# A change to a kernel

A Trainium2 kernel in raw Bass. Each change is traced through the code before it is run; then its result is given, and at the end why.

## The inputs

From the reference program:

~~~python
D_MODEL = 1024
BATCH = 1
SEQ = 1024
DEPTH = 1
GRID_W = 64
CTX_LEN = 256
HY_WIDTH = D_MODEL // 4
NA_HEAD_DIM = 64
NA_WIDTH = D_MODEL // 2
NA_HEADS = NA_WIDTH // NA_HEAD_DIM
LRU_WIDTH = D_MODEL // 4
LRU_BLOCKS = 4
MIX_WIDTH = HY_WIDTH + NA_WIDTH + LRU_WIDTH
IN_WIDTH = 3 * HY_WIDTH + 3 * NA_WIDTH + 2 * LRU_WIDTH
HY_ORDER = 2
HY_SHORT_CONV = 3
HY_BANDS = 16
HY_EMB = 2 * HY_BANDS + 1
HY_FILTER_HIDDEN = 64
HY_FAST_DECAY = 0.3
HY_SLOW_DECAY = 1.5
HY_DECAY_TARGET = 1e-2
NA_WIN_ROWS = 8
NA_WIN_COLS = 16
NA_COL_BLOCK = 16
NA_KEY_COLS = 32
LRU_CONV = 4
LRU_C = 8.0
D_FF = -(-8 * D_MODEL // (3 * 256)) * 256
RMS_EPS = 1e-6
NEG_INF = -1e30
kernel_name = 'hybrid_hyena_natten_rglru_diffusion_block'
~~~

The reference program's inputs, by name, type and shape:

~~~text
x: float32 [1, 1024, 1024]
c: float32 [1, 1024]
ctx: float32 [1, 256, 1024]
c_ctx: float32 [1024]
ada_w: float32 [1, 1024, 6144]
ada_b: float32 [1, 6144]
g_mix_pre: float32 [1, 1024]
g_mix_post: float32 [1, 1024]
g_ffn_pre: float32 [1, 1024]
g_ffn_post: float32 [1, 1024]
w_in: float32 [1, 1024, 2816]
w_out: float32 [1, 1024, 1024]
hy_conv_w: float32 [1, 3, 768]
hy_conv_b: float32 [1, 768]
hy_f_w1: float32 [1, 33, 64]
hy_f_b1: float32 [1, 64]
hy_f_w2: float32 [1, 64, 64]
hy_f_b2: float32 [1, 64]
hy_f_w3: float32 [1, 64, 1024]
hy_f_freq: float32 [1, 2, 64]
hy_bias: float32 [1, 2, 256]
na_rpb: float32 [1, 8, 15, 31]
lru_conv_w: float32 [1, 4, 256]
lru_conv_b: float32 [1, 256]
lru_wa: float32 [1, 2, 4, 64, 64]
lru_ba: float32 [1, 2, 256]
lru_wi: float32 [1, 2, 4, 64, 64]
lru_bi: float32 [1, 2, 256]
lru_lam: float32 [1, 2, 256]
ffn_w_gu: float32 [1, 1024, 5632]
ffn_w_down: float32 [1, 2816, 1024]
~~~

## The kernel

This version passes the check below. Parts that the changes do not touch are left out, as marked.

~~~python
import math
from contextlib import ExitStack
import numpy as np
import concourse.bass as bass
from concourse import mybir
F32 = mybir.dt.float32
F32R = mybir.dt.float32r
ALU = mybir.AluOpType
ACT = mybir.ActivationFunctionType
AX = mybir.AxisListType.X
ds = bass.ds
P = 128
D = 1024
SEQ = 1024
CTX = 256
KT = D // P
HALF = 512
GRID_W = 64
# ... lines 19 to 24 left out
FT = FF // P
ALL = CTX + SEQ
NEG = -1e30
EPS = 1e-6
# ... lines 29 to 31 left out
J_OUT, J_PRE = 0, 16
# ... lines 33 to 42 left out
TURNS = ((0, 2), (2, 6), (6, 10))
RESTS_POOL = ((0, 1, 2), (0, 1, 2), (0, 2))
# ... lines 45 to 51 stand in the diff
def lat_jobs():
    out = [(fi, *THIRDS[c]) for c in range(3) for fi in range(2)]
# ... lines 54 to 57 left out
FIRST = [min(j for j, job in enumerate(JOBS) if job[0] == fi) for fi in range(len(FEATS))]
LAST = [max(j for j, job in enumerate(JOBS) if job[0] == fi) for fi in range(len(FEATS))]
# ... lines 60 to 94 left out
    for rb, kind, _ in TABLES:
# ... lines 96 to 125 left out
    for kind, (rb, cols, local_first) in enumerate(TABLES):
# ... lines 127 to 129 left out
BLOCKS_Q = blocks()
# ... lines 131 to 135 left out
def program(nc, A, out):
    ctx = ExitStack()
    with ctx:
        base = 16512
        def at(name, off, shape, dt=F32):
            return nc.alloc_sbuf_tensor_at(name, [P] + list(shape), dt, offset=base + off)
        def sem(name):
            return ctx.enter_context(nc.semaphore(name))
        P_HY, P_Q, P_KV, P_XG, H_, S_, SM = 24576, 49152, 65536, 116736, 124928, 157696, 206848
        arena = nc.alloc_sbuf_tensor("arena", [P, 212832 // 4], F32)
        raw = at("raw", 0, [2, D])
        w_hi = at("w_hi", 8192, [2, D], F32R)
        w_lo = at("w_lo", 16384, [2, D], F32R)
# ... lines 149 to 183 left out
        dec = at("dec", S_ + 40960, [KT, HY])
        xin = [at(f"xin{r}", a, [D]) for r, a in enumerate((90112, 94208, 98304, 102400, 114688, 118784))]
        late_tiles = [at("late0", H_ + 30720, [2, ALL]), at("late1", H_ + 71680, [2, ALL])]
        def xin_all(n):
            return late_tiles[n - 8][:, :, 6 * P:10 * P] if n >= 8 else xin[n % 6][:].rearrange("p (a c) -> p a c", a=2)
# ... lines 189 to 195 stand in the diff
        l_i = [at("l_i0", P_KV + 5120, [ALL]), at("l_i1", V_ + 15360, [ALL])]
        l_a = [at("l_a0", P_KV + 10240, [ALL]), at("l_a1", P_Q, [ALL])]
# ... lines 198 to 202 left out
        fx = at("fx", P_HY, [90, HY])
# ... lines 204 to 214 left out
        tb = [at("tb0", S_ + 36864, [T_COLS]), at("tb1", V_, [T_COLS])]
        vtm = at("vtm", S_, [4, 18, P])
        ada1 = at("ada1x", V_ + 10752, [2, D])
        pr = at("pr", P_KV + 40960, [2, 2, 640])
        pT = at("pT", P_HY + 8192, [2, 2, 5, P])
        zpad = at("zpad", H_ + 26624, [BIAS_R * BIAS_C])
        x1h = [at("x1a", S_, [KT, HALF]), at("x1b", S_ + 16384, [KT, HALF])]
        yo = [at("yo0", H_, [KT, HALF]), at("yo1", P_KV + 16384, [KT, HALF])]
# ... lines 223 to 243 stand in the diff
        u1 = at("u1", S_ + 32768, [KT, HALF])
        sq1 = at("sq1", P_KV, [KT, HALF])
        T_OFF = (40960, 57344, 73728, 24576, 90112)
        t_hi = [at(f"t_hi{r}", a, [4, HALF], F32R) for r, a in enumerate(T_OFF)]
        t_lo = [at(f"t_lo{r}", a + 8192, [4, HALF], F32R) for r, a in enumerate(T_OFF)]
        tsum = at("tsum", 106496, [2, 4, HALF])
        st1 = at("st1", S_, [2, HALF])
        st2 = at("st2", S_ + 4096, [2, HALF])
        whi = [at(f"whi{r}", S_ + 8192 + 2048 * r if r < 4 else S_, [HALF], F32R) for r in range(NP)]
# ... lines 253 to 259 left out
        c22 = at("c22", S_ + 2048, [HALF])
        th0 = at("th0", H_ + 12288, [HALF])
        th1 = at("th1", H_ + 14336, [HALF])
        ab = [at("ab0", H_ + 16384, [HALF]), at("ab1", H_ + 18432, [HALF])]
        a0f = at("a0f", H_ + 20480, [2, HALF])
# ... lines 265 to 271 stand in the diff
            n = -(-n // 32) * 32
            t = at(name, so[0], shape)
# ... lines 274 to 276 left out
        ident = small("ident", [P])
        ones = small("ones", [P])
# ... lines 279 to 289 left out
        gffn = small("gffn", [KT])
        dsh = small("dsh", [4])
        ssq = small("ssq", [10])
        rx = small("rx", [10])
# ... lines 294 to 296 left out
        var4 = small("var4", [4])
        vcol = small("vcol", [4])
        rcol = small("rcol", [4])
        rstd4 = small("rstd4", [4])
# ... lines 301 to 303 left out
        ps = ctx.enter_context(nc.psum_tensor("ps", [P, 8, 512], F32))
        raw_ld = [sem("raw_ld0"), sem("raw_ld1")]
        hi_done, lo_done, job_done, acc_free = sem("hi_done"), sem("lo_done"), sem("job_done"), sem("acc_free")
# ... lines 307 to 325 left out
        achain = sem("achain")
        cols_ps, cols_ok = sem("cols_ps"), sem("cols_ok")
        silt_ok, sil_ok, silp_ok = sem("silt_ok"), sem("sil_ok"), sem("silp_ok")
        f_ps, f_arg, f_sin = sem("f_ps"), sem("f_arg"), sem("f_sin")
        k_ps, k_abs, k_eo, k_fix, kc_ok = [sem(n) for n in ("k_ps", "k_abs", "k_eo", "k_fix", "kc_ok")]
        amix_ok = sem("amix_ok")
        x_sq, x_rs, x_sqrt, x_n, x_tp, x_mod, x_hi, x_lo = [sem("x_" + n) for n in ("sq", "rs", "sqrt", "n", "tp", "mod", "hi", "lo")]
        lw_ld, l_conv, l_gp, l_gate, l_dve, l_act, l_done, lam_a, lam_d = [
            sem(n) for n in ("lw_ld", "l_conv", "l_gp", "l_gate", "l_dve", "l_act", "l_done", "lam_a", "lam_d")]
        c_ok, c_tp, c_ev, z_ok, z_tp, z_ev = [sem(n) for n in ("c_ok", "c_tp", "c_ev", "z_ok", "z_tp", "z_ev")]
        mask_ld, rz_ok, rz_ld, rp_ld, rs_ld, v_tp, v_ev, kl_ok, t_ok, qk_done, mx_ok, exp_ok, t_done, pt_a, pv_done, ot_free, modp, tz_ok = [
            sem(n) for n in ("mask_ld", "rz_ok", "rz_ld", "rp_ld", "rs_ld", "v_tp", "v_ev", "kl_ok", "t_ok", "qk_done",
                             "mx_ok", "exp_ok", "t_done", "pt_a", "pv_done", "ot_free", "modp", "tz_ok")]
        g_ld = [sem("g_ld0"), sem("g_ld1")]
# ... lines 340 to 349 stand in the diff
        pc_ld, PC_LD0 = g_ld, 256
        a_out, A_OUT0 = lraw_ld, 176
# ... lines 352 to 354 left out
        cg_out, CG_OUT0 = ada_ld, 256
        p1_ps, P1_PS0 = ljob, 54
        p1_ev, P1_EV0 = lhi, 22
# ... lines 358 to 362 left out
        x1_out, X1_OUT0 = par_ld, 272
        x1_ld, X1_LD0 = flt_ld, 32
# ... lines 365 to 368 left out
        m_ev, M_EV0 = c_ok, 6
        gate_ok, GATE_OK0 = c_ev, 6
        a_ok, A_OK0 = tz_ok, 2
        a0_hi, A0_HI0 = e_hi, 8
        a0_lo, A0_LO0 = e_lod, 3
        a1_hi, A1_HI0 = l_gate, 24
        a1_lo, A1_LO0 = x_lod, 8
        y0_ps, Y0_PS0 = i2_ps, 8
        y0_d, Y0_D0 = l_done, 4
        y0_a, Y0_A0 = l_act, 10
        p1_d = nc.dram_tensor("p1_d", (FT, P, HALF), F32, kind="Internal").ap()
# ... lines 380 to 387 stand in the diff
        w_gu = A["ffn_w_gu"][0].rearrange("(k p) n -> p k n", p=P)
        w_dn = A["ffn_w_down"][0].rearrange("(k p) n -> p k n", p=P)
# ... lines 390 to 405 left out
        HS = [slice(0, HALF), slice(HALF, SEQ)]
# ... lines 407 to 409 left out
        def lat_pieces(j):
# ... lines 411 to 424 left out
            row, end = max(a - CTX, 0) // GRID_W, (z - CTX) // GRID_W
            while row < end:
                g, r = row // 4, row % 4
                n = min(4 - r, end - row)
                x0 = CTX + row * GRID_W - a
# ... lines 430 to 436 stand in the diff
            bank = ps[:, 4 + g % 4, :]
            if g < 16:
# ... lines 439 to 454 left out
        def _(sp):
# ... lines 456 to 472 left out
            sp.dma_start(ones[:], A["ones"]).then_inc(par_ld, 16)
            def raw_dma(b, J, src, nk=KT, first=False):
                if not first:
                    sp.wait_ge(lo_done, J - 1)
                sp.dma_start(raw[:, b, 0:nk * P].rearrange("p (k n) -> p k n", n=P), src).then_inc(raw_ld[b], 16)
            def phase(J0, pairs, src, begin=1):
                with sp.Fori(begin, pairs) as i:
                    for b in range(2):
                        raw_dma(b, i * 2 + (J0 + b), src(i, b))
            def pair0(J0, src):
# ... lines 483 to 489 stand in the diff
                sp.dma_start(dst[:, q, :].rearrange("p (k n) -> p k n", n=P), src).then_inc(landed[q], 16)
            def lat_raw(fi):
# ... lines 492 to 494 left out
                sp.dma_start(raw[:, fi % 2, :].rearrange("p (k n) -> p k n", n=P), w_in[:, :, f * P:(f + 1) * P]).then_inc(lraw_ld[fi % 2], 16)
            sp.dma_start(hrow[0:1, :], A["hy_bias"].rearrange("a o c -> a (o c)")).then_inc(par_ld, 16)
            def k_raw(n):
                if n >= 2:
                    sp.wait_ge(klo, n - 1)
                sp.dma_start(raw[:, n % 2, :], A["ktab"][:, n * SEQ:(n + 1) * SEQ]).then_inc(kraw_ld[n % 2], 16)
# ... lines 501 to 566 left out
            def fft_filter(o):
                for j in range(RAD):
                    dst = kf1[:, j] if o else kf0[0][:, j] if j < 6 else kf0[1][:, j - 6]
# ... lines 570 to 615 left out
            for q in range(4):
                sp.dma_start(xr2[0][:, q, :], x_tok[q * P:(q + 1) * P, :]).then_inc(xr_ld, 16)
            phase(J_OUT, 4, src_o, 2)
            pair0(J_OUT + 8, src_o)
            sp.wait_ge(m_lo, 15)
            for q in range(4):
                sp.dma_start(xr2[1][:, q, :], x_tok[(4 + q) * P:(5 + q) * P, :]).then_inc(xr_ld, 16)
            phase(J_OUT + 8, 4, src_o)
            def gate_dma(f):
# ... lines 625 to 631 stand in the diff
            def cg_store(f):
                sp.wait_ge(c_eva, C_EVA0 + f + 1)
                sp.dma_start(cg_d[f], st2[:, f % 2, :]).then_inc(cg_out[f % 2], 16)
# ... lines 635 to 658 left out
            def act0_dma(i):
                if i >= 2:
                    sp.wait_ge(a0_lo, A0_LO0 + i - 1)
                sp.wait_ge(a_out[0], A_OUT0 + 16 * (i + 1))
                sp.dma_start(a0f[:, i % 2, :], act_d[0, i]).then_inc(a0_ld[i % 2], 16)
            def act1_dma(i):
                if i < 4:
                    sp.wait_ge(a_ok, A_OK0 + 2 * FT)
                else:
                    sp.wait_ge(a1_lo, A1_LO0 + i - 3)
                sp.wait_ge(a_out[1], A_OUT0 + 16 * (i + 1))
                sp.dma_start(a1f[:, i % 4, :], act_d[1, i]).then_inc(a1_ld[i % 4], 16)
            gate_dma(0)
            gate_dma(1)
            sp.wait_ge(n_x1, KT)
            sp.dma_start(x1_d, x1h[0][:].rearrange("p k n -> p (k n)")).then_inc(x1_out, 16)
            for f in range(FT):
                if f >= 2:
# ... lines 677 to 684 stand in the diff
            cg_store(FT - 2)
# ... lines 686 to 688 left out
            for u in range(FT):
                if 1 <= u < FT - 1:
                    first_dma(u + 1)
                if u + 2 < FT:
# ... lines 693 to 698 stand in the diff
                    act0_dma(2)
                act_store(u, 0)
# ... lines 701 to 730 stand in the diff
                act.wait_ge(raw_ld[b], half * 16 + 16)
                if not isinstance(J, int) or J >= 2:
                    act.wait_ge(job_done, J - 1)
                act.activation(w_hi[:, b, :], raw[:, b, :], ACT.Copy).then_inc(hi_done, 1)
# ... lines 735 to 737 left out
            def mean_square(n):
                place = SQUARES.index(n)
# ... lines 740 to 800 left out
            def head_of(J):
                split(J, J // 2, J % 2)
# ... lines 803 to 966 left out
            for g in VALUES_ACT:
                act.wait_ge(v_tp, g + 1)
                dst, src = value_tiles(g)
                act.activation(dst, src, ACT.Copy).then_inc(v_ev, 1)
            for n in range(33):
                if n < 32:
                    kind = BLOCKS_Q[n % 8][2]
                    L = BLOCKS_Q[n % 8][3] + CTX
                    for e in range(2):
# ... lines 976 to 978 left out
                        if n == e == 0:
                            act.wait_ge(z_tp, 1)
                            dst, src = mixed_channels(0)
# ... lines 982 to 1009 left out
            def root(N):
                act.wait_ge(n_var, N + 1)
                act.activation(vcol[:], vcol[:], ACT.Sqrt).then_inc(n_sqrt, 1)
# ... lines 1013 to 1016 left out
            def x1_squares(h, ks):
                dst = sq1 if h else x1sq
# ... lines 1019 to 1066 left out
            def gate_silu(u, h):
# ... lines 1068 to 1072 left out
                else:
                    act.wait_ge(m_ev, M_EV0 + 6 * u + 6)
# ... lines 1075 to 1077 left out
            def act0_head(i):
                act.wait_ge(a0_ld[i % 2], A0_LD0 + 16 * (i // 2 + 1))
                if i >= 2:
                    act.wait_ge(job_done, J_DN + i - 1)
                act.activation(a0h[:, i % 2, :], a0f[:, i % 2, :], ACT.Copy).then_inc(a0_hi, 1)
            def act1_head(i):
                act.wait_ge(a1_ld[i % 4], A1_LD0 + 16 * (i // 4 + 1))
# ... lines 1085 to 1094 stand in the diff
                if f == 8:
                    input_sums(0)
                if f >= 19:
                    for r in ((0, 1, 2), (3,), (4,))[f - 19]:
# ... lines 1099 to 1106 stand in the diff
                else:
                    act0_head(0)
                    act0_head(1)
                gate_silu(u, 1)
            for i in range(FT + 1):
                if 0 < i < FT:
                    head_of(J_DN + i + 1)
                    if i + 1 < FT:
# ... lines 1115 to 1154 stand in the diff
                pool.wait_ge(hi_done, i * 2 + (J0 + b + 1))
                pool.tensor_tensor(w_lo[:, b, :], raw[:, b, :], w_hi[:, b, :].bitcast(F32), ALU.subtract).then_inc(lo_done, 1)
            pool.memset(zpad[0:HEADS, :], 0.0).then_inc(rz_ok, 1)
            pool.memset(silp[:], 0.0).then_inc(silp_ok, 1)
            def rest_of(J):
                rest(0, J - J % 2, J % 2)
# ... lines 1161 to 1259 left out
            for f in range(FT):
                rest_of(J_PRE + f)
# ... lines 1262 to 1264 left out
            for u in range(FT):
                if u:
                    for r in range(NP):
# ... lines 1268 to 1275 stand in the diff
                def __init__(self):
                    self.n, self.i, self.per = 0, None, 0
                def __call__(self, ins):
                    ins.then_inc(dchain, 1)
                    self.n += 1
                    dve.wait_ge(dchain, self.n if self.i is None else self.i * self.per + self.n)
# ... lines 1282 to 1678 left out
            for g in VALUES_DVE:
                dve.wait_ge(v_tp, g + 1)
                dst, src = value_tiles(g)
# ... lines 1682 to 1684 left out
            for n in range(34):
                if n < 32:
# ... lines 1687 to 1691 left out
                    for e in range(2):
                        dve.wait_ge(t_ok, 12 * hp + 2 * kind + e + 1)
                        dve.tensor_tensor_reduce(out=pr[:, n % 2, e, 0:L + CTX], in0=s_flat(e, kind), in1=tb[e][:, at0:at0 + L + CTX],
                                                 scale=-1.0, scalar=3.0e38, op0=ALU.add, op1=ALU.min,
                                                 accum_out=amin[:, n % 2, e:e + 1]).then_inc(mx_ok, 1)
                    if n == 0:
                        dve.wait_ge(z_tp, 2)
                        dst, src = mixed_channels(1)
# ... lines 1700 to 1717 left out
            def add_square(v, k, acc, tmp):
                link(dve.tensor_tensor(acc[:] if k == 0 else tmp[:], v, v, ALU.mult))
                if k:
                    link(dve.tensor_tensor(acc[:], acc[:], tmp[:], ALU.add))
            def variance_of(N):
                dve.wait_ge(n_ps, N + 1)
                dve.tensor_scalar(vcol[:], ps[:, SUM_BANK[N], 0:4], 1.0 / D, EPS, ALU.mult, ALU.add).then_inc(n_var, 1)
            def inverse_root(N):
                dve.wait_ge(n_sqrt, N + 1)
                dve.reciprocal(rcol[:], vcol[:]).then_inc(n_rc, 1)
                dve.wait_ge(n_rb, N_RB0 + N + 1)
            def rstd_of(N):
                variance_of(N)
                inverse_root(N)
            def add_mixed(h, k):
                T = KT * h + k
                link(dve.scalar_tensor_tensor(a_f[:], yo[h][:, k, :], gmix[:, k:k + 1], rstd[2 * h], ALU.mult, ALU.mult))
# ... lines 1735 to 1741 stand in the diff
                    dve.wait_ge(n_sq, KT * h + k + 1)
                    link(dve.tensor_tensor(nrm[:], src[:, 0, :] if k == 1 else nrm[:], src[:, k, :], ALU.add))
            def ffn_input(k):
                dve.scalar_tensor_tensor(u0[:, k, :], x1h[0][:, k, :], affn[:, k:k + 1], rstd[1], ALU.mult, ALU.mult).then_inc(n_h, 1)
            def ffn_rest(k):
                dve.wait_ge(n_h, k + 1)
                dve.wait_ge(n_hh, k + 1)
                dve.scalar_tensor_tensor(hb_lo[:, k, :], u0[:, k, :], mod[:, 24 + k, 0:1], hb_hi[:, k, :].bitcast(F32),
                                         ALU.add, ALU.subtract).then_inc(n_hl, 1)
# ... lines 1751 to 1753 left out
            dve.nop().then_inc(n_sum, 1)
# ... lines 1755 to 1849 left out
            for u in range(FT):
# ... lines 1851 to 1877 left out
                dve.tensor_tensor(c12[:], x, ps[:, base + 2, :], ALU.add).then_inc(m_ev, 1)
# ... lines 1879 to 1882 left out
            for i in range(FT + 1):
                if i and i + 1 < FT:
                    dve.wait_ge(a0_hi, A0_HI0 + i + 2)
                    dve.tensor_tensor(a0l[:, (i + 1) % 2, :], a0f[:, (i + 1) % 2, :], a0h[:, (i + 1) % 2, :].bitcast(F32),
                                      ALU.subtract).then_inc(a0_lo, 1)
# ... lines 1888 to 1935 stand in the diff
                pe.wait_ge(hi_done, J + 1)
                for i_, k in enumerate(order or range(nk)):
                    if ready:
                        ready(k)
                    for n, x in enumerate(rhs(k)):
                        pe.matmul(dst, w_hi[:, b, k * P:(k + 1) * P], x, start=start and i_ == 0 and n == 0, stop=False)
                if between:
                    between()
                pe.wait_ge(lo_done, J + 1)
                for k in range(nk):
                    ins = pe.matmul(dst, w_lo[:, b, k * P:(k + 1) * P], rhs(k)[0], start=False, stop=stop and k == nk - 1)
                ins.then_inc(job_done, 1)
                return ins
# ... lines 1949 to 2087 left out
            def lat_job(j, between=None):
                fi, a, z = JOBS[j]
                b = fi % 2
                dst = ps[:, j % 2, 0:z - a]
# ... lines 2092 to 2178 left out
            def scores(n):
# ... lines 2180 to 2186 left out
                for i, (q_, k_) in enumerate(((qh[b], kh[b]), (qh[b], kl[b]), (ql[b], kh[b]))):
                    for part in range(2):
                        for e in range(2):
                            hh = slice(64 * e, 64 * e + 64)
                            if part == 0:
                                rhs = k_[hh, CTX + 256 * rb:CTX + 256 * rb + KROWS * GRID_W].rearrange("p (g k) -> p g k", g=3)[:, :, 4 * BLOCK_COLS[cb]:4 * (BLOCK_COLS[cb] + w)]
                                dst = ps[:, 2 * e, 512 - L:512] if local_first else ps[:, 2 * e + 1, 0:L]
                            else:
                                rhs = k_[hh, 0:CTX]
                                dst = ps[:, 2 * e + 1, 0:CTX] if local_first else ps[:, 2 * e, 512 - CTX:512]
# ... lines 2197 to 2224 left out
            def turn(u):
                b, kind = u % 2, BLOCKS_Q[u % 8][2]
# ... lines 2227 to 2276 left out
            def sum_over_features(N, acc):
                pe.wait_ge(n_sum, N + 1)
                for q in range(4):
                    ins = pe.matmul(ps[:, SUM_BANK[N], q:q + 1], acc[:, q * P:(q + 1) * P], ones[:, 0:1], start=True, stop=True)
                ins.then_inc(n_ps, 1)
            def spread_root(N):
                pe.wait_ge(n_rc, N_RC0 + N + 1)
                for q in range(4):
                    ins = pe.matmul(ps[:, ROOT_BANK[N], q * P:(q + 1) * P], rcol[:, q:q + 1].broadcast_to([P, P]), ident[:], start=True, stop=True)
                ins.then_inc(n_rb, 1)
# ... lines 2287 to 2325 left out
            def first_half(f, s):
                b, J, dst = f % 2, J_PRE + f, ps[:, 4 * s + f % 2, :]
# ... lines 2328 to 2357 left out
            def pair_product(u, r):
                dst = ps[:, 2 + 3 * (u % 2) + (0, 1, 2, 0, 2)[r], :]
# ... lines 2360 to 2363 left out
                if u == 1 and r == 0:
                    pe.wait_ge(c_eva, C_EVA0 + FT)
                    pe.wait_ge(n_var, 4)
                if r >= 3:
                    pe.wait_ge(m_ev, M_EV0 + 6 * u + (2 if r == 3 else 4))
                pe.wait_ge(wh_ok, WH_OK0 + NP * u + r + 1)
                for j in range(4):
                    if u == 0:
                        pe.wait_ge(tl_ok, TL_OK0 + NP * j + r + 1)
                    for x in (t_hi[r], t_lo[r]):
                        pe.matmul(dst, whi[r][:, j * P:(j + 1) * P], x[:, j, :], start=j == 0 and x is t_hi[r], stop=False)
                pe.wait_ge(wl_ok, WL_OK0 + NP * u + r + 1)
# ... lines 2376 to 2474 stand in the diff
        'lru_lam', 'ffn_w_gu', 'ffn_w_down']
def kernel(**inputs):
# ... lines 2477 to 2488 left out
~~~

## The check

Each version is built for the chip and then run in the instruction-level simulator with its race detector on. The run must end, and the outputs must be finite and agree with the reference within bounds. A version can fail by a data race, a semaphore race, a deadlock, NaN or inf, wrong values, a read of memory that it has not written, or a refusal by the build. The simulator fills memory that was never written with NaN and refuses most reads of bytes that still belong to an earlier tile. The race detector takes semaphore waits and drains, with what follows from them, as order. Queue order serves between TensorE's matmuls and transposes, except in the row-tile case below; on another engine it does not order a compute instruction's write after an earlier compute instruction's read, whatever the distance. It also counts as data races, when nothing orders them, two engines on one PSUM bank and 32-partition quadrant, reads included; two matmuls from different row tiles of one tiling mode into one bank and quadrant; and two Pool instructions in which different Q7 cores both read or both write the same 16 partitions, the cores being counted from each operand's start partition. A wait on an engine's compute instruction covers its earlier compute instructions. Most reads of SBUF or PSUM bytes last written under another tensor's name are refused, padding included.

## Change 1, to the kernel above

~~~diff
--- before.py
+++ after.py
@@ -45,7 +45,9 @@
 J_DN = J_PRE + FT
 J_D2 = J_DN + FT
 NP = 5
-M_LAST = (2, 3, 0, 1, 4, 5, 6, 7)
+LATE = 4
+TURN_UNIT = 3
+PIECES = (("a", 0), ("a", 1), ("b", 0), ("b", 1), ("b", 2), ("b", 3), ("a", 2), ("a", 3), ("g", 0))
 FEATS = (18, 19, 20, 21) + tuple(range(6)) + tuple(range(10, 18)) + tuple(range(6, 10))
 THIRDS = ((0, 448), (448, 896), (896, ALL))
 HALVES = ((CTX, CTX + HALF), (CTX + HALF, ALL))
@@ -189,7 +191,6 @@
         def xin_cols(n, k):
             return xin_all(n)[:, k // 4, (k % 4) * P:(k % 4 + 1) * P]
         xstat = [at(f"xstat{r}", a, [D]) for r, a in enumerate((S_ + 32768, S_ + 36864, H_ + 12288))]
-        xres = at("xres", S_ + 32768, [2, D])
         V_ = P_KV + 20480
         l_u = [at("l_u0", V_, [ALL]), at("l_u1", V_ + 5120, [ALL])]
         l_r = [at("l_r0", P_KV, [ALL]), at("l_r1", V_ + 10240, [ALL])]
@@ -223,21 +224,20 @@
         hm_hi = [at(f"hm_hi{k}", P_KV + 2048 * k, [HALF], F32R) for k in range(KT)]
         hm_lo = [at(f"hm_lo{k}", 81920 + 2048 * k if k < 2 else H_ + 14336 + 2048 * k, [HALF], F32R) for k in range(KT)]
         xr2 = [at("xr2", P_HY + 8192, [4, D]), at("xr3", P_HY + 24576, [4, D])]
-        yd = at("yd", S_ + 32768, [KT, HALF])
+        yd = at("yd", S_ + 32768, [4, D])
         hb3_hi = at("hb3_hi", S_ + 32768, [KT, HALF], F32R)
         hb3_lo = at("hb3_lo", P_KV + 32768, [KT, HALF], F32R)
         ysq = at("ysq", S_ + 16384, [HALF])
         yacc = at("yacc", S_ + 18432, [HALF])
         x1sq = at("x1sq", H_ + 16384, [KT, HALF])
-        ost = at("ost", S_ + 32768, [4, D])
-        x1t = at("x1t", H_, [4, D])
-        yta = at("yta", H_ + 16384, [4, HALF])
-        ydg = at("ydg", H_ + 24576, [2, HALF])
+        grow = at("grow", S_ + 4096, [D])
+        x1t0 = [at("x1t0", S_ + 8192, [2, D]), at("x1t1", H_ + 8192, [2, D])]
         a_hi = at("a_hi", P_HY, [FT, HALF], F32R)
         a_lo = at("a_lo", P_HY + 45056, [FT, HALF], F32R)
         F0 = P_HY + 90112
-        g_t = at("g_t", F0, [HALF])
-        sq = at("sq", F0, [2, HALF])
+        wl_hi = [at(f"wl_hi{n}", P_HY + 4096 * n, [D], F32R) for n in range(LATE)]
+        wl_lo = [at(f"wl_lo{n}", P_HY + 45056 + 4096 * n, [D], F32R) for n in range(LATE)]
+        sq = at("sq", F0, [D])
         a_f = at("a_f", F0 + 4096, [HALF])
         nrm = at("nrm", F0 + 8192, [HALF])
         u0 = at("u0", P_HY, [KT, HALF])
@@ -265,7 +265,6 @@
         a0h = at("a0h", H_ + 24576, [2, HALF], F32R)
         a0l = at("a0l", H_ + 28672, [2, HALF], F32R)
         a1f = at("a1f", H_, [4, HALF])
-        sqf = at("sqf", H_ + 28672, [HALF])
         so = [SM]
         def small(name, shape):
             n = 4 * int(np.prod(shape))
@@ -340,10 +339,11 @@
         rpad = nc.dram_tensor("rpad", (HEADS, BIAS_R, BIAS_C), F32, kind="Internal").ap()
         rskew = nc.dram_tensor("rskew", (HEADS, 16, BIAS_R, 32), F32, kind="Internal").ap()
         m_ld, n_sum, y_sq = sem("m_ld"), sem("n_sum"), sem("y_sq")
-        m_hi, m_lo, xr_ld, t_ev, n_sq, n_ps, n_var, n_sqrt, n_fin, n_tp, n_x1, n_h, n_hh, n_hl, t_tp, y_add = [
-            sem(n) for n in ("m_hi", "m_lo", "xr_ld", "t_ev", "n_sq", "n_ps", "n_var", "n_sqrt", "n_fin",
-                             "n_tp", "n_x1", "n_h", "n_hh", "n_hl", "t_tp", "y_add")]
-        dn_free = sem("dn_free")
+        m_hi, m_lo, xr_ld, t_ev, n_sq, n_ps, n_var, n_sqrt, n_tp, n_x1, n_h, n_hh, n_hl, t_tp = [
+            sem(n) for n in ("m_hi", "m_lo", "xr_ld", "t_ev", "n_sq", "n_ps", "n_var", "n_sqrt",
+                             "n_tp", "n_x1", "n_h", "n_hh", "n_hl", "t_tp")]
+        xp_ld = [sem("xp_ld0"), sem("xp_ld1")]
+        xt_out = [sem("xt_out0"), sem("xt_out1")]
         n_rc, N_RC0 = f1_ps, 8
         n_rb, N_RB0 = f1_cp, 8
         raw2_ld, RAW2_LD0 = kspec_ld, 128
@@ -380,8 +380,9 @@
         cg_d = nc.dram_tensor("cg_d", (FT, P, HALF), F32, kind="Internal").ap()
         act_d = nc.dram_tensor("act_d", (2, FT, P, HALF), F32, kind="Internal").ap()
         x1_d = nc.dram_tensor("x1_d", (P, KT * HALF), F32, kind="Internal").ap()
+        x1t_d = nc.dram_tensor("x1t_d", (4, P, D), F32, kind="Internal").ap()
         late_ld = [sem("late_ld0"), sem("late_ld1")]
-        o_tp, o_ev, st_out = sem("o_tp"), sem("o_ev"), [sem("st_out0"), sem("st_out1")]
+        o_ev, st_out = sem("o_ev"), [sem("st_out0"), sem("st_out1")]
         block = ctx.enter_context(nc.Block())
         w_in = A["w_in"][0].rearrange("(k p) n -> p k n", p=P)
         w_out = A["w_out"][0].rearrange("(k p) n -> p k n", p=P)
@@ -430,7 +431,7 @@
                 out.append((lat[:, g, r:r + n, :], src[:, x0:x0 + n * GRID_W].rearrange("p (r c) -> p r c", c=GRID_W), 1.0))
                 row += n
             return out
-        SUM_BANK, ROOT_BANK = (6, 7, 6, 6, 0), (7, 6, 6, 6, 1)
+        SUM_BANK, ROOT_BANK = (6, 7, 6, 6), (7, 6, 6, 6)
         def turn_bank(T):
             return 2 + T % 4 if T < KT else (2, 3, 7)[(T - KT) % 3]
         def value_tiles(g):
@@ -483,7 +484,6 @@
                 for b in range(2):
                     raw_dma(b, J0 + b, src(0, b), first=J0 == 0)
             src_o = lambda i, b: w_out[:, :, ds((i * 2 + b) * P, P)]
-            src_d = lambda j: w_dn[:, j % 3 * KT:min(j % 3 * KT + KT, FT), j // 3 * P:(j // 3 + 1) * P]
             def ada_dma(dst, q, n, src, landed):
                 if n is not None:
                     sp.wait_ge(mod_rd, n)
@@ -625,7 +625,18 @@
                 raw_dma(f % 2, J_PRE + f, w_gu[:, :, f * P:(f + 1) * P])
             def rows_dma(i):
                 sp.wait_ge(lo_done, J_DN + i - 1)
-                sp.dma_start(raw[:, i % 2, :], w_dn[:, i, :]).then_inc(raw_ld[i % 2], 16)
+                sp.dma_start(raw[:, i % 2, :], w_dn[:, i % FT, :]).then_inc(raw_ld[i % 2], 16)
+            def piece_dma(q):
+                if q < 2:
+                    sp.wait_ge(lo_done, J_DN)
+                    sp.wait_ge(x1_out, X1_OUT0 + 16)
+                else:
+                    sp.wait_ge(xt_out[q % 2], 16)
+                sp.dma_start(raw[:, q % 2, :].rearrange("p (k n) -> p k n", n=P),
+                             x1_d.rearrange("p (k n) -> p k n", n=HALF)[:, :, q * P:(q + 1) * P]).then_inc(xp_ld[q % 2], 16)
+            def piece_store(q):
+                sp.wait_ge(t_ev, PIECES.index(("a", q)) + 1)
+                sp.dma_start(x1t_d[q], raw[:, q % 2, :]).then_inc(xt_out[q % 2], 16)
             def p1_store(f):
                 sp.wait_ge(p1_ev, P1_EV0 + f + 1)
                 sp.dma_start(p1_d[f], st1[:, f % 2, :]).then_inc(p1_out[f % 2], 16)
@@ -677,8 +688,6 @@
                     cg_store(f - 2)
                 if f + 2 < FT:
                     gate_dma(f + 2)
-                else:
-                    rows_dma(f + 2 - FT)
                 p1_store(f)
                 if f in (16, 18):
                     pair_dma((f - 16) // 2)
@@ -693,6 +702,13 @@
                     pair_dma(u + 2)
                 if u:
                     act_store(u - 1, 1)
+                if u in (1, 2, 7, 8):
+                    piece_dma((1, 2, 7, 8).index(u))
+                if u in (5, 6, 11, 12):
+                    piece_store((5, 6, 11, 12).index(u))
+                if u in (17, 18):
+                    sp.wait_ge(xt_out[u - 17], 32)
+                    rows_dma(u - 17)
                 if u in (2, 3):
                     act0_dma(u - 2)
                 if u == FT - 1:
@@ -701,30 +717,26 @@
             act_store(FT - 1, 1)
             act1_dma(0)
             act1_dma(1)
-            sp.wait_ge(x1_out, X1_OUT0 + 16)
-            for i in range(FT):
-                if i + 2 < FT:
-                    rows_dma(i + 2)
-                    if i + 3 < FT:
-                        act0_dma(i + 3)
-                    act1_dma(i + 2)
-                else:
-                    raw_dma(i % 2, J_DN + i + 2, src_d(i + 2 - FT))
-                if 3 <= i < 3 + KT:
-                    c = (i - 3) * HALF
-                    sp.dma_start(x1h[0][:, i - 3, :], x1_d[:, c:c + HALF]).then_inc(x1_ld, 16)
             def outputs(q):
                 sp.wait_ge(o_ev, q + 1)
-                sp.dma_start(out[0, q * P:(q + 1) * P, :], xres[:, q % 2, :]).then_inc(st_out[q % 2], 16)
-            for j in range(2, 24):
-                raw_dma(j % 2, J_D2 + j, src_d(j), FT - 2 * KT if j % 3 == 2 else KT)
-                if j in (11, 14, 17, 20):
-                    outputs((j - 11) // 3)
+                sp.dma_start(out[0, q * P:(q + 1) * P, :], yd[:, q, :]).then_inc(st_out[q % 2], 16)
+            for i in range(2 * FT - 2):
+                rows_dma(i + 2)
+                if i + 3 < FT:
+                    act0_dma(i + 3)
+                if i + 2 < FT:
+                    act1_dma(i + 2)
+                if 3 <= i < 7:
+                    q = i - 3
+                    sp.dma_start(x1t0[q // 2][:, q % 2, :], x1t_d[q]).then_inc(x1_ld, 16)
+                if FT + 5 <= i < FT + 9:
+                    outputs(i - FT - 5)
             for q in range(4):
-                sp.wait_ge(o_ev, 5 + q)
-                sp.dma_start(out[0, (4 + q) * P:(5 + q) * P, :], ost[:, q, :]).then_inc(st_out[q % 2], 16)
+                for h in range(2):
+                    sp.wait_ge(o_ev, 5 + 2 * q + h)
+                    sp.dma_start(out[0, (4 + q) * P:(5 + q) * P, HS[h]], yd[:, q, HS[h]]).then_inc(st_out[h], 16)
             for b in range(2):
-                sp.wait_ge(st_out[b], 64)
+                sp.wait_ge(st_out[b], 96)
         @block.scalar
         def _(act):
             def split(J, half, b):
@@ -1085,10 +1097,23 @@
                 if i == 0:
                     act.wait_ge(prod, PROD0 + NP * FT)
                 act.activation(a_hi[:, i, :], a1f[:, i % 4, :], ACT.Copy).then_inc(a1_hi, 1)
+            def turned(n):
+                kind, q = PIECES[n]
+                src = ps[:, 0:2, :].rearrange("p a b -> p (a b)")
+                act.wait_ge(t_tp, n + 1)
+                if kind == "a":
+                    act.activation(raw[:, q % 2, :], src, ACT.Copy).then_inc(t_ev, 1)
+                elif kind == "b":
+                    act.activation(x1h[1][:, :, q * P:(q + 1) * P], src.rearrange("p (k n) -> p k n", n=P), ACT.Copy).then_inc(t_ev, 1)
+                else:
+                    for r in range(2):
+                        act.wait_ge(cg_out[r], CG_OUT0 + 16 * FT // 2)
+                    act.activation(grow[:], src, ACT.Copy).then_inc(t_ev, 1)
             chain = {2: lambda: root(2), 3: lambda: x1_squares(1, range(4)), 4: lambda: x1_squares(1, range(4, 8)),
                      6: lambda: root(3), 9: lambda: input_sums(1), 11: lambda: input_sums(2), 13: lambda: input_sums(3)}
             for f in range(FT):
-                head_of(J_PRE + f + 1)
+                if f + 1 < FT:
+                    head_of(J_PRE + f + 1)
                 if f in chain:
                     chain[f]()
                 first_copy(f)
@@ -1099,8 +1124,10 @@
                         pair_head(0, r)
             for u in range(FT):
                 gate_silu(u, 0)
-                if u == 0:
-                    head_of(J_DN + 1)
+                if 0 <= u - TURN_UNIT < len(PIECES):
+                    turned(u - TURN_UNIT)
+                if u >= FT - 2:
+                    head_of(J_DN + u - (FT - 2))
                 if u + 1 < FT:
                     for r in range(NP):
                         pair_head(u + 1, r)
@@ -1115,40 +1142,44 @@
                         act0_head(i + 1)
                 if i:
                     act1_head(i - 1)
-            for n, m in enumerate(M_LAST[1::2]):
-                if n < 3:
-                    act.wait_ge(y0_ps, Y0_PS0 + 2 * n + 2)
+            for q in (1, 3):
+                if q < 3:
+                    act.wait_ge(y0_ps, Y0_PS0 + q + 1)
                 else:
                     act.wait_ge(job_done, J_DN + FT)
-                act.activation(yd[:, m, :], ps[:, m, :], ACT.Copy).then_inc(y0_a, 1)
-            def x1_columns(q):
-                act.wait_ge(t_tp, q + 1)
-                act.activation(x1t[:, q, :], ps[:, 4 + 2 * (q % 2):6 + 2 * (q % 2), :].rearrange("p a b -> p (a b)"), ACT.Copy).then_inc(t_ev, 1)
-            def down_out(k):
-                act.wait_ge(job_done, J_D2 + 3 * k + 3)
-                if k >= 3:
-                    act.wait_ge(y_add, k - 2)
-                act.activation(sq[:, k % 2, :] if k else sqf[:], ps[:, 2 + k % 2, :], ACT.Square).then_inc(y_sq, 1)
-                if k >= 2:
-                    act.wait_ge(t_tp, 4 + k - 1)
-                act.activation(ydg[:, k % 2, :], ps[:, 2 + k % 2, :], ACT.Copy, scale=gffn[:, k:k + 1]).then_inc(dn_free, 1)
+                act.activation(yd[:, q, :], ps[:, 2 * q:2 * q + 2, :].rearrange("p a b -> p (a b)"), ACT.Copy).then_inc(y0_a, 1)
+            def row_squares(q):
+                if q % 2 == 0:
+                    act.wait_ge(y0_d, Y0_D0 + q // 2 + 1)
+                else:
+                    act.wait_ge(y0_a, Y0_A0 + q // 2 + 1)
+                if q:
+                    act.wait_ge(y_sq, q)
+                act.activation(sq[:], yd[:, q, :], ACT.Square, accum_out=ssq[:, q:q + 1]).then_inc(y_sq, 1)
+            def late_head(i):
+                J, n = J_DN + i, i - (2 * FT - LATE)
+                act.wait_ge(raw_ld[J % 2], 16 * (J // 2) + 16)
+                act.wait_ge(job_done, J_D2 + 2 * n + 2)
+                act.activation(wl_hi[n][:], raw[:, J % 2, :], ACT.Copy).then_inc(hi_done, 1)
             act.activation(arec[:, 0, :], ones[:, 0:2], ACT.Sqrt)
-            act.wait_ge(a1_lo, A1_LO0 + FT)
-            for j in range(23):
-                head_of(J_D2 + j + 1)
-                if j == 0:
-                    x1_columns(0)
-                    x1_columns(1)
-                if j % 3 == 0 and j:
-                    down_out(j // 3 - 1)
+            for j in range(1, FT - LATE):
+                head_of(J_D2 + j)
+                if j in (1, 2):
+                    row_squares(2 * j - 2)
+                    row_squares(2 * j - 1)
                 if j == 3:
-                    x1_columns(2)
-                    x1_columns(3)
-                if j == 4:
-                    root(4)
-            down_out(7)
-            act.wait_ge(n_var, 6)
-            act.activation(var4[:], var4[:], ACT.Sqrt).then_inc(n_sqrt, 1)
+                    act.wait_ge(n_var, 5)
+                    act.activation(var4[:], var4[:], ACT.Sqrt).then_inc(n_sqrt, 1)
+            for i in range(2 * FT - LATE, 2 * FT):
+                late_head(i)
+            for q in range(4):
+                for h in range(2):
+                    c = 2 * q + h
+                    act.wait_ge(y0_ps, Y0_PS0 + 3 + c + 1)
+                    act.wait_ge(y_sq, 4 + c)
+                    act.activation(sq[:, HS[h]], ps[:, c, :], ACT.Square, accum_out=rx[:, c:c + 1]).then_inc(y_sq, 1)
+                act.wait_ge(n_var, 6 + q)
+                act.activation(vcol[:, q:q + 1], vcol[:, q:q + 1], ACT.Sqrt).then_inc(n_sqrt, 1)
         @block.gpsimd
         def _(pool):
             def rest(i, J0, b):
@@ -1268,8 +1299,12 @@
                         pair_rest(u, r)
             rest_of(J_DN)
             rest_of(J_DN + 1)
-            for j in range(2, FT + 24):
+            for j in range(2, 2 * FT - LATE):
                 rest_of(J_DN + j)
+            for n in range(LATE):
+                J = J_DN + 2 * FT - LATE + n
+                pool.wait_ge(hi_done, J + 1)
+                pool.tensor_tensor(wl_lo[n][:], raw[:, J % 2, :], wl_hi[n][:].bitcast(F32), ALU.subtract).then_inc(lo_done, 1)
         @block.vector
         def _(dve):
             class Chain:
@@ -1735,7 +1770,7 @@
                 dve.wait_ge(n_tp, T + 1)
                 dve.tensor_tensor(x1h[h][:, k, :], a_f[:], ps[:, turn_bank(T), :], ALU.add).then_inc(n_x1, 1)
                 dve.wait_ge(n_x1, T + 1)
-            rstd = [ps[:, ROOT_BANK[N], :] for N in range(5)]
+            rstd = [ps[:, ROOT_BANK[N], :] for N in range(4)]
             def square_sums(h, ks):
                 src = sq1 if h else x1sq
                 for k in ks:
@@ -1888,48 +1923,33 @@
                 if i:
                     dve.wait_ge(a1_hi, A1_HI0 + i)
                     dve.tensor_tensor(a_lo[:, i - 1, :], a1f[:, (i - 1) % 4, :], a_hi[:, i - 1, :].bitcast(F32), ALU.subtract).then_inc(a1_lo, 1)
-            for n, m in enumerate(M_LAST[0::2]):
-                dve.wait_ge(y0_ps, Y0_PS0 + 2 * n + 1)
-                dve.tensor_scalar(yd[:, m, :], ps[:, m, :], 1.0, None, ALU.mult).then_inc(y0_d, 1)
-            dve.wait_ge(y0_a, Y0_A0 + 4)
-            dve.wait_ge(y0_d, Y0_D0 + 4)
-            for k in range(KT):
-                add_square(yd[:, k, :], k, nrm, a_f)
-            dve.nop().then_inc(n_sum, 1)
-            variance_of(4)
-            inverse_root(4)
-            dve.wait_ge(x1_ld, X1_LD0 + 16 * KT)
-            for k in range(KT):
-                link(dve.scalar_tensor_tensor(a_f[:], yd[:, k, :], gffn[:, k:k + 1], rstd[4], ALU.mult, ALU.mult))
-                link(dve.tensor_tensor(x1h[0][:, k, :], a_f[:], x1h[0][:, k, :], ALU.add))
-            dve.nop().then_inc(n_fin, 1)
-            for k in range(1, KT - 1):
-                dve.wait_ge(y_sq, k + 1)
-                link(dve.tensor_tensor(nrm[:], sqf[:] if k == 1 else nrm[:], sq[:, k % 2, :], ALU.add))
-                dve.nop().then_inc(y_add, 1)
-                if k == 4:
-                    dve.wait_ge(t_tp, 8)
-                    for q in range(4):
-                        dve.tensor_copy(yta[:, q, :], ps[:, 4 + q, :]).then_inc(t_ev, 1)
-                if k < 5:
-                    q = k - 1
-                    dve.wait_ge(o_tp, q + 1)
-                    if q >= 2:
-                        dve.wait_ge(st_out[q % 2], 16)
-                    dve.tensor_copy(xres[:, q % 2, :], ps[:, 0:2, :].rearrange("p a b -> p (a b)")).then_inc(o_ev, 1)
-            dve.nop().then_inc(n_sum, 1)
-            dve.wait_ge(n_ps, 6)
-            dve.tensor_scalar(var4[:].rearrange("p (c b) -> p b c", b=2), ps[:, 0:2, 0:2], 1.0 / D, EPS, ALU.mult, ALU.add).then_inc(n_var, 1)
+            for q in (0, 2):
+                dve.wait_ge(y0_ps, Y0_PS0 + q + 1)
+                dve.tensor_copy(yd[:, q, :], ps[:, 2 * q:2 * q + 2, :].rearrange("p a b -> p (a b)")).then_inc(y0_d, 1)
+            dve.wait_ge(y_sq, 4)
+            dve.tensor_scalar(var4[:], ssq[:, 0:4], 1.0 / D, EPS, ALU.mult, ALU.add).then_inc(n_var, 1)
+            dve.wait_ge(n_sqrt, 5)
+            link(dve.reciprocal(rstd4[:], var4[:]))
+            dve.wait_ge(x1_ld, X1_LD0 + 64)
+            dve.wait_ge(t_ev, len(PIECES))
+            for q in range(4):
+                link(dve.scalar_tensor_tensor(yd[:, q, :], yd[:, q, :], rstd4[:, q:q + 1], grow[:], ALU.mult, ALU.mult))
+                dve.tensor_tensor(yd[:, q, :], yd[:, q, :], x1t0[q // 2][:, q % 2, :], ALU.add).then_inc(o_ev, 1)
             for b in range(2):
                 dve.wait_ge(st_out[b], 32)
-            dve.wait_ge(t_ev, 8)
-            dve.wait_ge(n_sqrt, 6)
-            link(dve.reciprocal(rstd4[:], var4[:]))
-            dve.wait_ge(t_tp, 4 + KT)
             for q in range(4):
-                dve.scalar_tensor_tensor(ost[:, q, 0:HALF], yta[:, q, :], rstd4[:, q:q + 1], x1t[:, q, 0:HALF], ALU.mult, ALU.add)
-                dve.scalar_tensor_tensor(ost[:, q, HALF:D], ps[:, 4 + q, :], rstd4[:, q:q + 1], x1t[:, q, HALF:D],
-                                         ALU.mult, ALU.add).then_inc(o_ev, 1)
+                dve.wait_ge(y_sq, 4 + 2 * q + 1)
+                link(dve.tensor_tensor(yd[:, q, HS[0]], ps[:, 2 * q, :], grow[:, HS[0]], ALU.mult))
+                dve.wait_ge(y_sq, 4 + 2 * q + 2)
+                link(dve.tensor_tensor(vcol[:, q:q + 1], rx[:, 2 * q:2 * q + 1], rx[:, 2 * q + 1:2 * q + 2], ALU.add))
+                dve.tensor_scalar(vcol[:, q:q + 1], vcol[:, q:q + 1], 1.0 / D, EPS, ALU.mult, ALU.add).then_inc(n_var, 1)
+                link(dve.tensor_tensor(yd[:, q, HS[1]], ps[:, 2 * q + 1, :], grow[:, HS[1]], ALU.mult))
+                dve.wait_ge(n_sqrt, 6 + q)
+                link(dve.reciprocal(rcol[:, q:q + 1], vcol[:, q:q + 1]))
+                for h in range(2):
+                    y = yd[:, q, HS[h]].rearrange("p (k n) -> p k n", n=P)
+                    dve.scalar_tensor_tensor(y, y, rcol[:, q:q + 1], x1h[1][:, 4 * h:4 * h + 4, q * P:(q + 1) * P],
+                                             ALU.mult, ALU.add).then_inc(o_ev, 1)
         @block.tensor
         def _(pe):
             def product(J, b, dst, rhs, nk=KT, start=True, stop=True, between=None, ready=None, order=None):
@@ -2376,99 +2396,95 @@
                 for j in range(4):
                     ins = pe.matmul(dst, wlo[r][:, j * P:(j + 1) * P], t_hi[r][:, j, :], start=False, stop=j == 3)
                 ins.then_inc(prod, 1)
+            def turn_residual(n):
+                kind, q = PIECES[n]
+                if n:
+                    pe.wait_ge(t_ev, n)
+                else:
+                    pe.wait_ge(p1_ev, P1_EV0 + FT)
+                    pe.wait_ge(n_x1, 2 * KT)
+                if kind == "a":
+                    pe.wait_ge(xp_ld[q % 2], 16 * (q // 2 + 1))
+                for k in range(KT):
+                    dst = ps[:, k // 4, (k % 4) * P:(k % 4 + 1) * P]
+                    if kind == "g":
+                        ins = pe.matmul(dst, gffn[:, k:k + 1].broadcast_to([P, P]), ident[:], start=True, stop=True)
+                    else:
+                        src = raw[:, q % 2, k * P:(k + 1) * P] if kind == "a" else x1h[1][:, k, q * P:(q + 1) * P]
+                        ins = pe.transpose(dst, src, ident[:])
+                ins.then_inc(t_tp, 1)
             for u in range(FT):
+                if 0 <= u - TURN_UNIT < len(PIECES):
+                    turn_residual(u - TURN_UNIT)
                 for r in range(NP):
                     pair_product(u, r)
-            for i in range(FT):
-                J, b = J_DN + i, i % 2
-                pe.wait_ge(hi_done, J + 1)
-                pe.wait_ge(a0_lo, A0_LO0 + i + 1)
-                def head(m):
-                    if i == 0 and m == 0:
-                        pe.wait_ge(p1_ev, P1_EV0 + FT)
-                    if i == 0 and m == 2:
-                        pe.wait_ge(m_ev, M_EV0 + 6 * (FT - 1))
-                    if i == 0 and m == 5:
-                        pe.wait_ge(m_ev, M_EV0 + 6 * FT)
-                    for x in (a0h, a0l):
-                        pe.matmul(ps[:, m, :], w_hi[:, b, m * P:(m + 1) * P], x[:, b, :], start=i == 0 and x is a0h, stop=False)
-                def tail(m):
-                    return pe.matmul(ps[:, m, :], w_lo[:, b, m * P:(m + 1) * P], a0h[:, b, :], start=False, stop=i == FT - 1)
-                if i < FT - 1:
-                    for m in range(KT):
-                        head(m)
-                    pe.wait_ge(lo_done, J + 1)
-                    for m in range(KT):
-                        ins = tail(m)
+            def bank_free(i, c):
+                if i == 0 and c == 0:
+                    pe.wait_ge(t_ev, len(PIECES))
+                if i == 0 and c == 2:
+                    pe.wait_ge(m_ev, M_EV0 + 6 * (FT - 1))
+                if i == 0 and c == 5:
+                    pe.wait_ge(m_ev, M_EV0 + 6 * FT)
+                if i == FT and c % 4 == 0:
+                    pe.wait_ge(y0_d, Y0_D0 + c // 4 + 1)
+                if i == FT and c % 4 == 2:
+                    pe.wait_ge(y0_a, Y0_A0 + c // 4 + 1)
+            def tokens(i, x, q):
+                qs = slice(q * P, (q + 1) * P)
+                return (a0h, a0l)[x][:, i % 2, qs] if i < FT else (a_hi, a_lo)[x][:, i - FT, qs]
+            def weights(i, x):
+                n = i - (2 * FT - LATE)
+                return (wl_hi, wl_lo)[x][n][:] if n >= 0 else (w_hi, w_lo)[x][:, i % 2, :]
+            def row_product(i, c, ax, wx):
+                if ax == 0 and wx == 0:
+                    bank_free(i, c)
+                return pe.matmul(ps[:, c, :], tokens(i, ax, c // 2), weights(i, wx)[:, HS[c % 2]],
+                                 start=i % FT == 0 and ax == 0 and wx == 0, stop=i % FT == FT - 1 and wx == 1)
+            def row_ready(i):
+                pe.wait_ge(hi_done, J_DN + i + 1)
+                if i < FT:
+                    pe.wait_ge(a0_hi, A0_HI0 + i + 1)
                 else:
-                    pe.wait_ge(lo_done, J + 1)
-                    for m in M_LAST:
-                        head(m)
-                        ins = tail(m)
-                        if m != M_LAST[-1]:
-                            ins.then_inc(y0_ps, 1)
+                    pe.wait_ge(a1_hi, A1_HI0 + i - FT + 1)
+            def rest_ready(i):
+                if i < FT:
+                    pe.wait_ge(a0_lo, A0_LO0 + i + 1)
+                else:
+                    pe.wait_ge(a1_lo, A1_LO0 + i - FT + 1)
+            def row(i):
+                row_ready(i)
+                for c in range(8):
+                    row_product(i, c, 0, 0)
+                rest_ready(i)
+                for c in range(8):
+                    row_product(i, c, 1, 0)
+                pe.wait_ge(lo_done, J_DN + i + 1)
+                for c in range(8):
+                    ins = row_product(i, c, 0, 1)
                 ins.then_inc(job_done, 1)
-            def output_turns(q):
-                for k in range(KT):
-                    ins = pe.transpose(ps[:, k // 4, (k % 4) * P:(k % 4 + 1) * P],
-                                       x1h[0][:, k, q * P:(q + 1) * P], ident[:])
-                ins.then_inc(o_tp, 1)
-            def down_job(k, c):
-                nk = KT if c < 2 else FT - 2 * KT
-                if c == 0:
-                    if k < 2:
-                        pe.wait_ge(y0_a if k else y0_d, (Y0_A0 if k else Y0_D0) + 1)
-                    else:
-                        pe.wait_ge(dn_free, k - 1)
-                if k == 0:
-                    pe.wait_ge(a1_lo, A1_LO0 + c * KT + nk)
-                product(J_D2 + 3 * k + c, (3 * k + c) % 2, ps[:, 2 + k % 2, :],
-                        lambda i: (a_hi[:, c * KT + i, :], a_lo[:, c * KT + i, :]), nk, start=c == 0, stop=c == 2)
-            def x1_columns(q):
-                for k in range(KT):
-                    ins = pe.transpose(ps[:, 4 + 2 * (q % 2) + k // 4, (k % 4) * P:(k % 4 + 1) * P],
-                                       x1h[1][:, k, q * P:(q + 1) * P], ident[:])
-                ins.then_inc(t_tp, 1)
-            def down_columns(k):
-                pe.wait_ge(dn_free, k + 1)
-                for q in range(4):
-                    ins = pe.transpose(ps[:, 4 + q, (k % 4) * P:(k % 4 + 1) * P], ydg[:, k % 2, q * P:(q + 1) * P], ident[:])
-                ins.then_inc(t_tp, 1)
-            for k in range(KT):
-                for c in range(3):
-                    down_job(k, c)
-                    if k == 0 and c == 0:
-                        pe.wait_ge(y0_a, Y0_A0 + 4)
-                        pe.wait_ge(y0_d, Y0_D0 + 4)
-                        x1_columns(0)
-                        x1_columns(1)
-                    if k == 1 and c == 0:
-                        sum_over_features(4, nrm)
-                    if k == 1 and c == 1:
-                        spread_root(4)
-                if k == 0:
-                    pe.wait_ge(t_ev, 2)
-                    x1_columns(2)
-                    x1_columns(3)
-                else:
-                    pe.wait_ge(t_ev, 4 if k < 5 else 8)
-                    down_columns(k - 1)
-                if k == 2:
-                    pe.wait_ge(n_fin, 1)
-                if 2 <= k < 6:
-                    if k > 2:
-                        pe.wait_ge(o_ev, k - 2)
-                    output_turns(k - 2)
-            pe.wait_ge(n_sum, 6)
-            for half in range(2):
-                for last in range(2):
-                    if last and half == 0:
-                        pe.wait_ge(y_sq, KT)
-                    for q in (2 * half, 2 * half + 1):
-                        src = sq[:, (KT - 1) % 2, q * P:(q + 1) * P] if last else nrm[:, q * P:(q + 1) * P]
-                        ins = pe.matmul(ps[:, q % 2, q // 2:q // 2 + 1], src, ones[:, 0:1], start=not last, stop=last == 1)
-            ins.then_inc(n_ps, 1)
-            down_columns(KT - 1)
+            for i in range(FT - 1):
+                row(i)
+            row_ready(FT - 1)
+            rest_ready(FT - 1)
+            pe.wait_ge(lo_done, J_DN + FT)
+            for q in range(4):
+                for c in (2 * q, 2 * q + 1):
+                    for ax, wx in ((0, 0), (1, 0), (0, 1)):
+                        ins = row_product(FT - 1, c, ax, wx)
+                ins.then_inc(y0_ps if q < 3 else job_done, 1)
+            for i in range(FT, 2 * FT - LATE):
+                row(i)
+            for c in range(8):
+                for i in range(2 * FT - LATE, 2 * FT):
+                    if c == 0:
+                        row_ready(i)
+                        rest_ready(i)
+                    for ax in range(2):
+                        row_product(i, c, ax, 0)
+                    if c == 0:
+                        pe.wait_ge(lo_done, J_DN + i + 1)
+                    ins = row_product(i, c, 0, 1)
+                ins.then_inc(y0_ps, 1)
 _INS = ['x', 'c', 'ctx', 'c_ctx', 'ada_w', 'ada_b', 'g_mix_pre', 'g_mix_post', 'g_ffn_pre', 'g_ffn_post',
         'w_in', 'w_out', 'hy_conv_w', 'hy_conv_b', 'hy_f_w1', 'hy_f_b1', 'hy_f_w2', 'hy_f_b2', 'hy_f_w3',
         'hy_f_freq', 'hy_bias', 'na_rpb', 'lru_conv_w', 'lru_conv_b', 'lru_wa', 'lru_ba', 'lru_wi', 'lru_bi',
~~~

### Trace

1. Hunks in order.
- Constants: `M_LAST` goes; `LATE = 4`, `TURN_UNIT = 3` and nine `PIECES` come.
- `xres` is removed.
- `yd` becomes [4, D]. New tiles: `grow` (S_+4096), `x1t0` (S_+8192, H_+8192), `wl_hi`/`wl_lo` over `a_hi`/`a_lo`, `sq` as [D]. `sqf` goes.
- Semaphores: `xp_ld`, `xt_out` added; `n_fin`, `y_add`, `dn_free`, `o_tp` removed. DRAM `x1t_d` added.
- `SUM_BANK`, `ROOT_BANK` are shortened; `src_d` goes.
- SP: `rows_dma` wraps at FT; `piece_dma` and `piece_store` use `raw`; rows 0, 1 move to u = 17, 18; outputs come from `yd`.
- ACT: `turned`, `head_of(J_DN..)` moved, `row_squares`, `late_head`, final squares.
- Pool: late rests.
- DVE: `rstd` shortened, new epilogue.
- PE: `turn_residual` in banks 0, 1; token-major down products in banks 0 to 7.

2. Constants. D_FF = ceil(8192/768)·256 = 2816, so FT = 22, J_DN = 38, J_D2 = 60. Late rows are i = 40..43.

3. Do the pieces in `raw` race with its earlier users? `piece_dma` waits `lo_done >= 38`. Pool's `rest_of(37)` is the last reader and itself waits `hi_done`, so both readers are covered. q = 2, 3 wait `xt_out[q % 2] >= 16`, the store of q − 2. ACT's `turned` overwrites `raw` after `t_tp`, and the transposes that read it precede that increment. `piece_store(2)` waits `t_ev >= 7`, `piece_store(3)` waits 8, matching places 6 and 7 of `PIECES`. `rows_dma(0/1)` follow `xt_out >= 32`. Each `xp_ld` slot has one DMA in flight. Closed.

4. Can the u loop lock? PE turns piece n at u = 3 + n, before `pair_product(u)`. Piece 0 needs `piece_dma(0)` from SP's u = 1, piece 6 (u = 9) needs SP's u = 7, which needs the store at u = 5, which needs `t_ev >= 1` from ACT's u = 3. SP's u = 6 store needs ACT's u = 4; u = 11, 12 need ACT's u = 9, 10. Each of these dependencies points to an earlier unit. SP reaches `piece_dma(0)` after `act_store(0, 1)` and `pair_dma(3)`, whose waits are left out. ACT's `turned(n)` stands after `gate_silu(u, 0)`, which needs products of u − 1; PE issued those before the turn, so no cycle.

5. Banks 0, 1. The first turn waits `p1_ev >= P1_EV0 + FT`, later ones `t_ev >= n`. `pair_product` uses banks 2 + 3(u % 2) + {0, 1, 2}, that is 2..7. `first_half` with s = 0 uses banks 0, 1, and the removed code freed bank 0 with the same `p1_ev` wait. `bank_free(0, 0)` waits `t_ev >= 9`. No overlap is visible.

6. In-place `x1h[1]`. Piece ("b", q) reads columns qP..(q+1)P of all k and ACT writes the same columns after `t_tp`. Element [p, k, qP + n] then holds token qP + p, feature kP + n, which is what the last DVE op reads with k = 4h..4h+3. PE waits `n_x1 >= 16` for the writer. Earlier readers of `x1h[1]` (`x1_squares(1, ..)` on ACT, the DVE op filling `u1`) feed `input_sums` and the `t_hi`/`t_lo` tiles that `pair_product(0)` waits on through `tl_ok`; that PE wait precedes `t_tp`. The intermediate lines are left out.

7. New tiles against live ones. `grow` is S_+4096..8192, exactly `st2`; ACT waits `cg_out[r] >= 256 + 176`, all 11 stores per slot. `whi[0..3]` lie at S_+8192..16384 and `whi[4]` at S_..+2048, `c22` at +2048..4096, so none overlaps `grow`. `x1t0[0]` covers `whi[0..3]` and `x1t0[1]` covers H_+8192..16384, with `th0`, `th1`. Their loads come at i = 3..6, after `rows_dma(5)` waited `lo_done >= 42`: Pool's job 41 follows ACT's `split(41)`, which waited `job_done >= 40`, after all pair products. `act1_dma(0)` also waited `a_ok` for 2·FT. `a1f` ends at H_+8192. The loads read `x1t_d` after `xt_out >= 32` on SP. `sq` is F0..F0+4096 and stops at `a_f`. Where `wlo` lies is left out.

8. Weight counts. Job J in slot J % 2 expects `raw_ld >= 16·(J//2) + 16`; the pieces use other semaphores, so the count holds. The loop gives `rows_dma(2..43)`. `rows_dma(i)` waits `lo_done >= J − 1`, the rest of job J − 2. ACT heads: 38, 39 at u = 20, 21; 40..60 in the i loop (i = 1..21); 61..77 for j = 1..17; 78..81 late. Pool rests 38..77 and four late ones. `job_done`: rows 0..20 give 59, row 21 gives 60, rows 22..39 give 78. `head_of(38)` at u = 20 needs SP's u = 17, behind no later unit. The sequences are contiguous.

9. Late weights. `wl_hi[n]` covers `a_hi[:, 2n:2n+2]`, last read by rows 22 + 2n and 23 + 2n, done at `job_done` = 62 + 2n; the wait is `J_D2 + 2 * n + 2`, equal. `wl_lo[n]` follows through `hi_done`. The late rows read `a_hi[:, 18..21]`, at byte 36864 and up, clear of the 16384 bytes overwritten. PE reads under the `wl_` names. ACT's earlier writes of `a_hi` are covered since PE waited `a1_hi`.

10. Row 21 evacuation. `y0_ps` gets +1, +2, +3 for q = 0, 1, 2. DVE copies banks 0–1 at +1 and 4–5 at +3; ACT copies 2–3 at +2 and 6–7 at `job_done >= 60`, while PE is on later banks. Row 22 waits `y0_d` +1 (c = 0), `y0_a` +1 (c = 2), `y0_d` +2 (c = 4), `y0_a` +2 (c = 6). Is there a cycle with `head_of(60)`? It needs `job_done >= 59` only. Each bank holds one group with one `start`, as the Trainium skill, "PSUM — Partial Sum Buffer", requires of groups sharing a bank.

11. First-half norm. `row_squares` chains by `y_sq` (1..4). DVE reads `ssq` at `y_sq >= 4`, which also orders its in-place `yd` writes after ACT's reads. `n_var` stood at 4 (N = 0..3), becomes 5; ACT waits 5; `n_sqrt` becomes 5. `link` orders the product before the add. `x1_ld` gets four loads, waited at +64. `outputs(q)` at i = 27..30 waits `o_ev >= q + 1`, which depends on `head_of(63)` and thus rows already issued. Whether `accum_out` starts from zero rests on the left-out `mean_square` form.

12. Second half. `st_out[b] >= 32` is awaited before `yd` is rewritten; later stores wait `o_ev >= 5`, so cannot meet it. ACT reads bank c at `y0_ps` +4 + c; DVE reads it at `y_sq >= 5 + c`, after ACT, while PE writes higher banks. `sq` rewrites wait `y_sq >= 4 + c`. `vcol[:, q]`: add, link, scale, `n_var` = 6 + q, Sqrt, `n_sqrt` = 6 + q, reciprocal, link. ACT's Sqrt q needs DVE, which needs squares 2q, 2q + 1, already issued. `o_ev` ends at 12; `st_out[b]` at 32 + 64 = 96. DVE's read of `x1h[1]` follows `t_ev >= 9`.

13. Do adjacent unlinked DVE ops conflict? The unlinked add on `yd[:, q]` is followed by a linked op on `yd[:, q+1]`; the last one is covered by `st_out`. The final pair touches disjoint halves. Operands carry one PSUM input at most; the broadcast `gffn` matmul has the form of `spread_root`.

14. Weighing. No printed line yields a fault. The riskiest new access is ACT's in-place write of `x1h[1]`, closed against PE by `act.wait_ge(t_tp, n + 1)` and against earlier readers only through `tl_ok` and lines left out; next is `grow` over `st2`, closed by the `cg_out` waits. The version is expected to pass, with the residual risk a race in omitted code.

Verdict before the run: it passes the check (chance of passing: 66 in 100).

### Result

The version passed the check. It also gave the right result on a Trainium2 chip.

## Why change 1 passed

A near version failed with a semaphore race:

~~~text
SemaphoreRace: PE (I-13901) increments semaphore 104:job_done from 59 to 60 and is not ordered after Activation (I-3193)'s wait for it >= 59, which can be met by PE (I-13872) (incremented it to 59) and also by this update: on hardware the wait may pass after either.
~~~

From that version to this one:

~~~diff
--- before.py
+++ after.py
@@ -1144,5 +1144,8 @@
                     act1_head(i - 1)
             for q in (1, 3):
-                act.wait_ge(y0_ps, Y0_PS0 + q + 1)
+                if q < 3:
+                    act.wait_ge(y0_ps, Y0_PS0 + q + 1)
+                else:
+                    act.wait_ge(job_done, J_DN + FT)
                 act.activation(yd[:, q, :], ps[:, 2 * q:2 * q + 2, :].rearrange("p a b -> p (a b)"), ACT.Copy).then_inc(y0_a, 1)
             def row_squares(q):
@@ -1173,5 +1176,5 @@
                 for h in range(2):
                     c = 2 * q + h
-                    act.wait_ge(y0_ps, Y0_PS0 + 4 + c + 1)
+                    act.wait_ge(y0_ps, Y0_PS0 + 3 + c + 1)
                     act.wait_ge(y_sq, 4 + c)
                     act.activation(sq[:, HS[h]], ps[:, c, :], ACT.Square, accum_out=rx[:, c:c + 1]).then_inc(y_sq, 1)
@@ -1936,10 +1939,10 @@
                 dve.wait_ge(st_out[b], 32)
             for q in range(4):
-                for h in range(2):
-                    dve.wait_ge(y0_ps, Y0_PS0 + 4 + 2 * q + h + 1)
-                    link(dve.tensor_tensor(yd[:, q, HS[h]], ps[:, 2 * q + h, :], grow[:, HS[h]], ALU.mult))
+                dve.wait_ge(y_sq, 4 + 2 * q + 1)
+                link(dve.tensor_tensor(yd[:, q, HS[0]], ps[:, 2 * q, :], grow[:, HS[0]], ALU.mult))
                 dve.wait_ge(y_sq, 4 + 2 * q + 2)
                 link(dve.tensor_tensor(vcol[:, q:q + 1], rx[:, 2 * q:2 * q + 1], rx[:, 2 * q + 1:2 * q + 2], ALU.add))
                 dve.tensor_scalar(vcol[:, q:q + 1], vcol[:, q:q + 1], 1.0 / D, EPS, ALU.mult, ALU.add).then_inc(n_var, 1)
+                link(dve.tensor_tensor(yd[:, q, HS[1]], ps[:, 2 * q + 1, :], grow[:, HS[1]], ALU.mult))
                 dve.wait_ge(n_sqrt, 6 + q)
                 link(dve.reciprocal(rcol[:, q:q + 1], vcol[:, q:q + 1]))
@@ -2469,6 +2472,5 @@
                     for ax, wx in ((0, 0), (1, 0), (0, 1)):
                         ins = row_product(FT - 1, c, ax, wx)
-                ins.then_inc(y0_ps, 1)
-            pe.nop().then_inc(job_done, 1)
+                ins.then_inc(y0_ps if q < 3 else job_done, 1)
             for i in range(FT, 2 * FT - LATE):
                 row(i)
~~~

The tightest place is the end of row 21, where PE must signal both the evacuation of banks 6–7 and the end of job 59. `ins.then_inc(y0_ps if q < 3 else job_done, 1)` puts the 60th `job_done` on the last matmul. ACT takes that same count for its q = 3 copy, and its later `y0_ps` waits drop to `Y0_PS0 + 3 + c + 1`.

The rule comes from the Trainium skill, "PSUM — Partial Sum Buffer": matmuls complete in program order, while a `nop` runs on the sequencer and waits only for dispatch. With every printed `job_done` increment on a matmul, 59 means row 20 has finished.

The near version used `pe.nop().then_inc(job_done, 1)`. In the message, I-13901 is likely that `nop`, I-13872 row 20's last matmul, and I-3193 the wait `job_done >= J - 1` of `head_of(60)`. PE's waits before the `nop` do not imply 59: `hi_done >= 60` follows `split(59)`, which waited only `job_done >= 58`. The `nop` could therefore supply the 59th count and let job 60 refill slot 0, which row 20 uses (not run on a chip). Message and skill page agree. The removed code had the same protection: its last `tail` matmul carried `job_done`.

The trace in hindsight. The forecast was right. Steps 8 to 12 decided it; their counts recompute (59, 60, 78; 62 + 2n; 12; 96). Step 10 says `head_of(60)` "needs `job_done >= 59` only"; it also waits `raw_ld[0] >= 496`, from `rows_dma(22)` behind `lo_done >= 59`, which forms no cycle. Steps 8 and 10 counted the 60th `job_done` without noting that a matmul carries it, and step 14 ranked `x1h[1]` and `grow` above it. Steps 4, 6, 7 and 11 rested on left-out lines (`act_store`, `pair_dma`, readers of `x1h[1]`, `wlo`, `mean_square`). The pass settles these for the check: no deadlock, no race reported, values within bounds.

To carry over. When a change makes one PE group signal two events, check which instruction carries each increment of the counting semaphore: it must be a matmul, or be ordered after the other engine's wait or after the increments that the wait counts, since a trailing `nop` ordered after neither can meet another engine's wait meant for an earlier matmul.
